# A change to a kernel

A Trainium2 kernel in Tile for eight cores. Each change is traced through the code before it is run; then its result is given, and at the end why.

## The inputs

From the reference program:

~~~python
D_MODEL = 1024
BATCH = 1
SEQ = 256
DEPTH = 2
MIX_WIDTH = D_MODEL
ATT_WIDTH = MIX_WIDTH // 2
FOURIER_WIDTH = MIX_WIDTH - ATT_WIDTH
N_HEADS = 8
HEAD_DIM = ATT_WIDTH // (2 * N_HEADS)
V_HEAD_DIM = 2 * HEAD_DIM
N_FGROUPS = 4
FGROUP_DIM = FOURIER_WIDTH // N_FGROUPS
IN_COLS = 3 * ATT_WIDTH + FOURIER_WIDTH
D_FF = ((8 * D_MODEL + 3 * 256 - 1) // (3 * 256)) * 256
Q_BLOCK = 128
LN_EPS = 1e-5
SUBLN_EPS = 1e-5
ALPHA = (2.0 * DEPTH) ** 0.25
BETA = (8.0 * DEPTH) ** -0.25
LAMBDA_STD = 0.1
DEPTH_2 = 1
N_ATTN_HEADS = 8
HEAD_DIM_2 = 64
ATTN_WIDTH = N_ATTN_HEADS * HEAD_DIM_2
N_CONV_GROUPS = 8
CONV_GROUP_DIM = 64
CONV_WIDTH = N_CONV_GROUPS * CONV_GROUP_DIM
CONV_KSIZE = 3
D_FF_2 = 2816
N_SUBLAYERS = 3
N_MOD = 3
EPS = 1e-6
FFN_RES_WEIGHT = 0.5
MIX_IN_WIDTH = 3 * CONV_WIDTH + 3 * ATTN_WIDTH + 2 * D_MODEL
_drawn_inputs = setup_float32
def setup_float32(seed=0):
    out = dict(first_inputs(seed))
    for name, value in second_inputs(seed + 1).items():
        if name != "x":
            out[name + "_2"] = value
    return out
def setup_float32(seed=0):
    import zlib
    import numpy as np
    out = dict(_drawn_inputs(seed))
    spreads = {}
    factors = {'ln_in_g': 4.515,
     'ln_in_b': 3.253,
     'lam_params': 4.548,
     'subln_g': 8.0,
     'b_f': 8.0,
     'ln1_g': 3.511,
     'ln1_b': 3.409,
     'ln2_g': 3.604,
     'ln2_b': 3.498,
     'norm1_g_2': 8.0,
     'norm2_g_2': 7.262,
     'b_merge_2': 8.0,
     'norm3_g_2': 64.0,
     'final_g_2': 7.961,
     'w_attn_out_2': 3.144}
    for name, (base, spread) in spreads.items():
        noise = np.random.default_rng([zlib.crc32(name.encode()), seed]).standard_normal(out[name].shape)
        drawn = base * np.exp(spread * noise) if base else spread * noise
        out[name] = __import__('jax').numpy.asarray(drawn.astype(out[name].dtype))
    for name, factor in factors.items():
        out[name] = (out[name] * factor).astype(out[name].dtype)
    return out
def setup_inputs():
    return {k: jnp.asarray(v).astype(jnp.bfloat16) for k, v in setup_float32(0).items()}
~~~

## The kernel

This version passes the check below. Parts that the changes do not touch are left out, as marked.

~~~python
import math
import numpy as np
import ml_dtypes
import concourse.bass as bass
from concourse import mybir
BF = mybir.dt.bfloat16
HF = mybir.dt.float16
F32 = mybir.dt.float32
I32 = mybir.dt.int32
ALU = mybir.AluOpType
ACT = mybir.ActivationFunctionType
AX = ("core_a", "core_b", "hbm")
ALPHA = 4.0 ** 0.25
NG = 2
N = 16
TG = 128
# ... lines 17 to 37 left out
def kernel(tc, ins, outs):
    nc = tc.nc
    out = outs[0]
    V, S, T, SY, GP = nc.vector, nc.scalar, nc.tensor, nc.sync, nc.gpsimd
# ... lines 42 to 54 left out
    for tb in range(2):
# ... lines 56 to 65 left out
    with tc.sbuf_pool(name="w", bufs=1) as wp, tc.sbuf_pool(name="a", bufs=2) as ap, tc.sbuf_pool(name="a1", bufs=1) as a1, \
            tc.psum_pool(name="ps", bufs=1) as pp:
        def wt(shape, name, dt=BF):
            return wp.tile(shape, dt, name=name)
        def ps_mm(shape, dt=F32):
            return pp.tile(shape, dt, tag="mm", bufs=4, name="psmm")
        def ps_y(shape, dt=F32):
# ... lines 73 to 80 left out
        S.dma_start(out=cb16[:], in_=cbm_d[:])
# ... lines 82 to 85 left out
        cm = wt([128, 9, 128], "cm", HF)
        S.dma_start(out=cm[:], in_=cmat_d[:])
        ident, i32, i16, i64, iahi, ialo = (cm[:, k] for k in range(6))
        C128, S128, maskneg = cm[:, 6], cm[:, 7], cm[:, 8]
        eps5 = wt([128, 1], "eps5", F32)
        eps6 = wt([128, 1], "eps6", F32)
# ... lines 92 to 109 left out
        win, wo, wg, wu, wd = {}, {}, {}, {}, {}
# ... lines 111 to 156 left out
        wf = wt([128, 2, 64], "wf")
# ... lines 158 to 218 left out
        def pump1(after=None):
# ... lines 220 to 225 left out
        def pump(us, after=None):
            while us > 0 and state["i"] < len(loads):
                us -= pump1(after)
        def pump_to(n, after=None):
# ... lines 230 to 233 left out
        def pv(c0):
            return P[:, c0:c0 + 8]
        def bc(a):
            return a.unsqueeze(2).to_broadcast([128, 8, N])
        def bcn(a):
            return a.unsqueeze(1).to_broadcast([128, 8, N])
# ... lines 240 to 249 left out
        with tc.collective(replica_groups=GROUPS, shared_outs=shared, sems=45) as cc, \
                tc.manual_schedule(engines={E.PE, E.Activation, E.DVE, E.Pool, E.SP}):
            semi = iter(cc.sems)
            def gather(dst, src, pat):
                s = next(semi)
                inc = cc.remote_dma_broadcast_einops(dst, src, remote_sem=s, repeat=pat)
                cc.wait_inc(s, inc, acquire=[dst])
            def ag_x(i, j, xb):
                gather(Xb[i][:, :, j, :], xb.rearrange("p c n -> p (c n)"), "R p f -> S p R f")
# ... lines 259 to 262 left out
            def rs(i, j, part):
                s = next(semi)
# ... lines 265 to 267 left out
            def warm(n):
                ps = ps_mm([128, 512])
                for _ in range(n):
                    T.matmul(ps[:], lhsT=wz[:, 0:128], rhs=wz[:], start=True, stop=True)
            def sumres(res):
                ps = ps_s([128, 8, N])
# ... lines 274 to 279 left out
            def sumr(i, j, st, ps=None):
                fresh = ps is None
                if fresh:
                    ps = ps_s([128, 8, N])
                o = ps[:].rearrange("p c n -> p (c n)")
                for r in range(8):
                    T.matmul(o, lhsT=st, rhs=Rb[i][j][:, r, :], start=(r == 0 and fresh), stop=(r == 7),
                             skip_group_check=True)
                return ps[:]
            def new_h():
                return ap.tile([128, 8, N], F32, name="h", bufs=6)
            def new_xb():
                return ap.tile([128, 8, N], HF, name="xb", bufs=6)
            def new_t():
# ... lines 294 to 301 stand in the diff
                return [st[:, k, :] for k in range(len(srcs))]
            def square(y):
                yb = ap.tile([128, 8, N], BF, name="yb1")
                S.activation(yb[:], y, ACT.Square)
                return yb
            def rinv(st, eps, k=0):
                n, w = st.shape
                r = ap.tile([n, w], F32, name="ln_r", bufs=4)
                S.activation(r[:], st, ACT.Ln, bias=eps[0:n, :])
                bias = {"bias": lnr[k][0:n, :]} if k else {}
                return r, S.activation(r[:], r[:], ACT.Exp, scale=-0.5, **bias)
            H = [None, None]
            def gpt(o, a, b, op):
                return GP.tensor_tensor(o, a, b, op)
            def split_h(j, t):
                hi, lo = new_xb(), new_xb()
                GP.tensor_copy(hi[:], t[:])
                gpt(lo[:], t[:], hi[:], ALU.subtract)
                H[j] = (hi[:], lo[:])
            def ln_first(ys, g, b, pumpB):
                ymr = []
                for j in range(NG):
                    y = ys[j]
                    yb2 = ap.tile([128, 2, 8, N], BF, name="yb2")
                    S.copy(yb2[:, 0], y)
                    S.activation(yb2[:, 1], y, ACT.Square)
                    stm, stq = mean8(yb2[:, 0])[0], mean8(yb2[:, 1])[0]
                    if j == 0:
                        warm(3)
                    m2 = ap.tile([128, N], F32, name="ln_m2")
                    S.activation(m2[:], stm, ACT.Square)
                    m = ap.tile([128, N], F32, name="ln_m")
                    S.copy(m[:], stm)
                    var = ap.tile([128, N], F32, name="ln_var")
                    V.scalar_tensor_tensor(var[:], stq, 1e-5, m2[:], ALU.add, ALU.subtract)
                    r = ap.tile([128, N], F32, name="ln_r", bufs=4)
                    S.activation(r[:], var[:], ACT.Ln)
                    S.activation(r[:], r[:], ACT.Exp, scale=-0.5)
                    t, xb = new_t(), new_xb()
                    tt(t[:], y, bcn(m[:]), ALU.subtract)
                    tt(t[:], t[:], bc(g), ALU.mult)
                    tt(t[:], t[:], bcn(r[:]), ALU.mult)
                    last = tt(xb[:], t[:], bc(b), ALU.add)
                    ag_x(0, j, xb[:])
                    if j == 1:
                        pump(pumpB, last)
                    ymr.append((t, xb))
# ... lines 349 to 351 left out
                for j in range(NG):
                    t, xb = ymr[j]
                    mh, = mean8(xb[:])
                    tt(t[:], t[:], bcn(mh), ALU.subtract)
                    gpt(t[:], t[:], bc(b), ALU.add)
                    split_h(j, t)
# ... lines 358 to 377 stand in the diff
                    if j == 1:
                        pump(pumpB, last)
                    tt(t[:], t[:], bcn(mg), ALU.subtract)
                    def post():
                        gpt(t[:], t[:], bcn(r[:]), ALU.mult)
                        gpt(t[:], t[:], bc(bcen), ALU.add)
                        split_h(j, t)
                    posts.append(post)
                posts = []
                def finish():
# ... lines 388 to 405 stand in the diff
                for c in range(8):
                    T.transpose(xt[j][:, c, :], xo[j][:, c * 128:(c + 1) * 128], cb16[0:16, 0, 0:16])
            P0 = wt([128, 16], "P0", F32)
            pt = ps_mm([128, 128], BF)
# ... lines 410 to 423 stand in the diff
                for l in range(2):
                    V.tensor_tensor(lp[:, l], lamr[:, l, 0::2], lamr[:, l, 1::2], ALU.mult)
                ls = wt([128, 4], "ls", F32)
                V.reduce_sum(ls[:], lp[:].rearrange("p l a d -> p (l a) d"), axis=mybir.AxisListType.X)
                S.activation(le[:], ls[:], ACT.Exp)
            def prep_lam2():
                for l in range(2):
                    li = 0.8 - 0.6 * math.exp(-0.3 * l)
                    V.scalar_tensor_tensor(neglam[l][:], le[:, 2 * l + 1:2 * l + 2], -li, le[:, 2 * l:2 * l + 1], ALU.add, ALU.subtract)
            PM = wt([128, 4], "PM", F32)
            def prep_pm():
                pt = ps_mm([128, 4], BF)
# ... lines 436 to 440 left out
            P16 = wt([128, 128], "P16", HF)
            P5 = wt([128, 48], "P5", F32)
            bcen = wt([128, 48], "bcen", F32)
            def prep_p():
                pt = ps_mm([128, 128], BF)
# ... lines 446 to 448 left out
                V.tensor_scalar(P5[:], P[:, 16:64], 2.0 ** -5, None, ALU.mult)
            def prep_p2():
                pm = ps_mm([128, 48])
                T.matmul(pm[:], lhsT=ones, rhs=P16[:, 32:80], start=True, stop=True)
                bm = wt([128, 6], "bm", F32)
                V.reduce_sum(bm[:], pm[:].rearrange("p (a c) -> p a c", c=8), axis=mybir.AxisListType.X)
                V.tensor_tensor(bcen[:].rearrange("p (a c) -> p a c", c=8), P[:, 32:80].rearrange("p (a c) -> p a c", c=8),
                                bm[:].unsqueeze(2).to_broadcast([128, 6, 8]), ALU.subtract)
# ... lines 457 to 460 left out
            def csum(key, w):
                n = w.shape[0]
                cacc[key] = wt([n, 1], f"cacc{len(cacc)}", F32)
                center_sum(w, cacc[key][:])
            def csub(key, w, eng):
                acc, b = cacc[key][:], w.bitcast(BF)
                if eng is S:
                    S.mul(acc, acc, -1.0 / 1024)
                    S.activation(w, b, ACT.Identity, bias=acc)
                elif eng is GP:
                    GP.tensor_scalar(acc, acc, 1.0 / 1024, None, ALU.mult)
                    GP.tensor_tensor(w, b, acc.to_broadcast([w.shape[0], 1024]), ALU.subtract)
                else:
                    V.tensor_scalar(acc, acc, 1.0 / 1024, None, ALU.mult)
                    V.tensor_scalar(w, b, acc, None, ALU.subtract)
            NB = 64
            def bias_mm(pb, cols, v):
                for k, (get, n) in cols:
                    for c in range(8):
                        T.matmul(pb[0:n, k, :], lhsT=get(c), rhs=v[:, c:c + 1].to_broadcast([128, NB]), start=(c == 0), stop=(c == 7))
            Bf = {}
            def ffn_bias(l, v, half):
                w = (wg, wu)[half][l]
                pb = ps_mm([128, 3, NB])
                bias_mm(pb, [(m, (lambda c, m0=m0, mf=mf: w[c // 2][:, c % 2, m0:m0 + mf], mf)) for m, (m0, mf) in enumerate(MF)], v)
                B = ap.tile([128, 3], F32, name=f"Bf{half}")
                V.tensor_copy(B[:, 0:2], pb[:, 0:2, 0])
                V.tensor_copy(B[0:96, 2:3], pb[0:96, 2:3, 0])
                Bf[l, half] = B
            def nat(a, j):
                return a.rearrange("p (s j n) -> p s j n", s=8, j=2)[:, :, j, :]
            def proj1(ps, w, X, ncol, j):
                for c in range(8):
                    m = T.matmul(nat(ps, j), lhsT=w[:, c, 0:ncol], rhs=X[:, :, j, c * N:(c + 1) * N],
                                 start=(c == 0), stop=(c == 7))
                return m
            BANKS = ((0, 4), (4, 6), (6, 8))
            def part_mm(srcs, ws, allocs):
                ys = [al([128, c1 - c0, TG]) for al, (c0, c1) in zip(allocs, BANKS)]
                last = len(srcs) - 1
                for y, (c0, c1) in zip(ys, BANKS):
                    for m in range(len(srcs)):
                        for c in range(c0, c1):
                            T.matmul(y[:, c - c0, :], lhsT=ws[m][:, c * 128:(c + 1) * 128], rhs=srcs[m],
                                     start=(m == 0 and c == c0), stop=(m == last), skip_group_check=True)
                return ys
            def part_send(i, j, ys):
                part = ap.tile([128, 8, 8, N], HF, name="part", tag="part", bufs=2)
                for y, (c0, c1), cp in zip(ys, BANKS, (S.copy, V.tensor_copy, S.copy)):
                    last = cp(part[:, :, c0:c1, :], y[:].rearrange("p c (s n) -> p s c n", s=8))
                rs(i, j, part[:].rearrange("p s c n -> p s (c n)"))
                if j == 1:
                    pump(GAP.get(i, 0.0), last)
                return last
            GAP = {0: 1.4, 2: 1.4, 5: 1.4}
            YA, YB = (ps_y, ps_y, ps_s), (ps_mm, ps_mm, ps_mm)
# ... lines 517 to 523 stand in the diff
                            T.matmul(ps[0:mf, m, :].rearrange("p (s n) -> p s n", s=8), lhsT=w[c // 2][:, c % 2, m0:m0 + mf],
                                     rhs=X[:, :, j, c * N:(c + 1) * N], start=(c == 0), stop=(c == 7))
                def scale_r(t, ps, j, ms, k):
                    n = ms.stop - ms.start
                    V.tensor_tensor(t[0:k, ms], ps[0:k, ms], rows(i, j)[0:k].unsqueeze(1).to_broadcast([k, n, TG]), ALU.mult)
                def silu1(g, j):
                    t = ap.tile([128, 3, TG], F32, name="tg")
                    gc = ap.tile([128, 3, TG], F32, name="gc")
                    for ms, k in MS:
                        scale_r(t, g, j, ms, k)
                        for m in range(ms.start, ms.stop):
                            V.tensor_scalar(gc[0:k, m], t[0:k, m], bg[0:k, m:m + 1], -40.0, ALU.add, ALU.max)
                    for ms, k in MS:
                        S.activation(gc[0:k, ms], gc[0:k, ms], ACT.Exp, scale=-1.0)
                    for ms, k in MS:
                        S.activation(gc[0:k, ms], gc[0:k, ms], ACT.Ln, bias=one1[0:k, :])
                    for ms, k in MS:
                        S.activation(gc[0:k, ms], gc[0:k, ms], ACT.Exp, scale=-1.0, bias=lns[0:k, :])
                    return gc, t
                def silu2(gct):
                    gc, t = gct
                    for ms, k in MS:
                        n = ms.stop - ms.start
                        gpt(t[0:k, ms], t[0:k, ms], bg[0:k, ms].unsqueeze(2).to_broadcast([k, n, TG]), ALU.add)
# ... lines 548 to 553 stand in the diff
                        scale_r(t, u, j, ms, k)
                        for m in range(ms.start, ms.stop):
# ... lines 556 to 562 stand in the diff
                if fin:
# ... lines 564 to 577 stand in the diff
                    csub(("o", 1), wo[1][:], GP)
                aB = glu(cB, uB, 1)
                ysA = part_mm(aA, wdl, YA)
                part_send(i, 0, ysA)
                ysB = part_mm(aB, wdl, YB)
                part_send(i, 1, ysB)
            bt = wt([128, 80], "bt", F32)
            ca = wt([128, 8], "ca", HF)
            mo = wt([128, 9], "mo", F32)
# ... lines 587 to 589 left out
            sh16 = wt([128, 3, 8], "sh16", HF)
            gG = [wt([128, 8], f"gG{k}", F32) for k in range(3)]
            Gs = [wt([128, 8], f"Gs{k}", F32) for k in range(3)]
            def ada_in():
                pt = ps_mm([128, 128], BF)
                T.transpose(pt[:, 0:72], brow[0:72, :], cb16[0:72, 0, 0:72])
                T.transpose(pt[:, 72:80], crow[0:8, :], cb16[0:8, 0, 0:8])
                V.tensor_copy(bt[:], pt[:, 0:80])
                ct = wt([128, 8], "ct", F32)
                V.tensor_scalar(ct[:], bt[:, 72:80], -40.0, None, ALU.max)
                S.activation(ct[:], ct[:], ACT.Exp, scale=-1.0)
                V.tensor_scalar(ct[:], ct[:], 1.0, None, ALU.add)
                V.reciprocal(ct[:], ct[:])
                V.tensor_tensor(ca[:], ct[:], bt[:, 72:80], ALU.mult)
            def ada_mm(ms):
                pm = ps_mm([128, len(ms), NB])
                for k, m in enumerate(ms):
# ... lines 607 to 613 stand in the diff
                for k in range(3):
                    V.scalar_tensor_tensor(Gm[k][:], mod[:, 3 * k + 1], 1.0, pv(80 + 8 * k), ALU.add, ALU.mult)
                for k in range(3):
                    V.tensor_scalar(Gs[k][:], Gm[k + 1][:] if k < 2 else pv(104), 2.0 ** -8, None, ALU.mult)
                    V.tensor_tensor(gG[k][:], gatem[k], Gs[k][:], ALU.mult)
            Bm1 = wt([128, 3], "Bm1", F32)
            def mix_bias(k0, k1):
                pb = ps_mm([128, 3, NB])
                wqv, wk, wuu = win[1]
                bias_mm(pb, [(k, (lambda c, w=w: w[:, c, :], n)) for k, (w, n) in enumerate(((wk, 64), (wqv, 128), (wuu, 128)))][k0:k1],
                        P16[:, 64:72])
                if k0 == 0:
                    V.tensor_copy(Bm1[0:64, 0:1], pb[0:64, 0:1, 0])
                    V.tensor_copy(Bm1[:, 1:2], pb[:, 1:2, 0])
                else:
                    V.tensor_copy(Bm1[:, 2:3], pb[:, 2:3, 0])
            def mix1(hop, l, Bm=None, fin=None):
                X = Xb[hop]
                wqv, wk, wuu = win[l]
                pss = [[ps_y([128, 256]) for _ in range(2)], [ps_s([128, 256]) for _ in range(2)]]
                pqv, pk, pu = ps_mm([128, 256]), ps_mm([64, 256]), ps_mm([128, 256])
                qT = a1.tile([64, 256], HF, name="qT")
                kT = a1.tile([64, 256], HF, name="kT")
                vT = a1.tile([128, 256], HF, name="vT")
                uT = a1.tile([128, 256], HF, name="uT")
                tk, tq, tu = (a1.tile([n, 256], F32, name=f"t{k}") for k, n in (("k", 64), ("q", 128), ("u", 128)))
# ... lines 640 to 652 stand in the diff
                        scaled(tk, pk, j)
                        S.activation(nat(kT[:], j), nat(tk[:], j), ACT.Identity, bias=Bm[0:64, 0:1])
                        scaled(tq, pqv, j)
                        V.tensor_scalar(nat(qT[:], j), nat(tq[0:64], j), Bm[0:64, 1:2], qscale, ALU.add, ALU.mult)
                        if j == 0:
                            scaled(tu, pu, j)
                for qb in range(2):
                    for cp in range(2):
                        T.matmul(pss[qb][cp][:], lhsT=ident, rhs=sd[:, qb, :], start=True, stop=False,
                                 skip_group_check=True)
                if l == 0:
                    proj1(pu[:], wuu, X, 128, 0)
                    S.mul(qT[:], pqv[0:64, :], qscale)
# ... lines 666 to 673 stand in the diff
                                 rhs=kT[32 * cp:32 * cp + 32, :], start=False, stop=True, skip_group_check=True)
                proj1(pu[:], wuu, X, 128, 1)
                mx = a1.tile([128, 4], F32, name="mx")
                sm = a1.tile([128, 4], F32, name="sm")
                e = a1.tile([128, 2, 2, 256], HF, name="e", tag="u1")
                D = a1.tile([128, 4, 128], HF, name="D", tag="u2")
                rr = a1.tile([128, 4], F32, name="rr")
                for qb in range(2):
                    for cp in range(2):
                        ix = qb * 2 + cp
                        V.tensor_reduce(out=mx[:, ix:ix + 1], in_=pss[qb][cp][:], axis=mybir.AxisListType.X, op=ALU.min)
                        S.activation(e[:, qb, cp, :], pss[qb][cp][:], ACT.Exp, bias=mx[:, ix:ix + 1], scale=-1.0,
# ... lines 686 to 704 stand in the diff
                        for cp in range(2):
                            T.matmul(pas[qb][:, kb, :], lhsT=e[:, qb, cp, kb * 128:(kb + 1) * 128],
                                     rhs=D[:, 2 * qb + cp, :], start=(cp == 0), stop=(cp == 1))
                def dscale(eng, k):
                    if k % 2:
                        V.tensor_scalar(D[:, k, :], ident, rr[:, k:k + 1], neglam[l][:], ALU.mult, ALU.mult)
                    elif eng is V:
                        V.tensor_scalar(D[:, k, :], ident, rr[:, k:k + 1], None, ALU.mult)
                    else:
                        S.mul(D[:, k, :], ident, rr[:, k:k + 1])
                V.reciprocal(rr[:, 0:2], sm[:, 0:2])
# ... lines 716 to 728 stand in the diff
                V.tensor_copy(v[:], pvt[:])
# ... lines 730 to 738 stand in the diff
                qs = [slice(0, 128), slice(128, 256)]
                pos = [ps_mm([64, 128]) for _ in range(2)]
                for qb in range(2):
                    for kb in range(2):
                        T.matmul(pos[qb][:], lhsT=v[:, kb, :], rhs=aT[:, qb, kb, :], start=(kb == 0), stop=(kb == 1))
                    S.activation(osq[:, qs[qb]], pos[qb][:], ACT.Square)
                psts = [ps_s([64, 128]) for _ in range(2)]
                pf2 = ps_y([128, 256])
                k = 0
                for ab in range(2):
                    for tb in range(2):
                        T.matmul(pf2[64:128, :], lhsT=uab[:, tb, ab * 64:(ab + 1) * 64], rhs=cs[:, 2 * ab + tb, :],
                                 start=(k == 0), stop=(k == 3))
                        k += 1
                for qb in range(2):
                    T.matmul(psts[qb][:], lhsT=cb16[0:64, 1, 0:64], rhs=osq[:, qs[qb]], start=True, stop=True)
                    S.activation(orr[:, qs[qb]], psts[qb][:], ACT.Ln, scale=16.0, bias=eps5[0:64, :])
# ... lines 756 to 761 stand in the diff
                S.activation(af[64:128, :], pf2[64:128, :], ACT.Identity, bias=PM[64:128, l:l + 1])
# ... lines 763 to 788 stand in the diff
            def ln_rms_hop(i):
                res = [sumres(h) for h in H]
# ... lines 791 to 830 stand in the diff
                if fill0:
                    fill0()
                hs = [None, None]
                def head(j):
                    ps = sumr(i, j, st)
                    t, xb, h = new_t(), new_xb(), new_h()
                    tt(t[:], ps, bc(gG[k - 1][:]), ALU.mult)
                    tt(xb[:], t[:], HG[j][:], ALU.add)
                    ag_x(i + 1, j, xb[:])
                    t = new_t()
# ... lines 841 to 848 stand in the diff
                    h = H[j]
                    def post():
                        HG[j] = new_h()
                        gpt(HG[j][:], h, bc(Gs[k][:]), ALU.mult)
                    posts.append(post)
                posts = []
                def finish():
# ... lines 856 to 870 stand in the diff
            def mixer_bias(ks):
                pb = ps_mm([128, 5, NB])
                ws = (wmC, wmB, wmA, wmGa, wmGb)
                bias_mm(pb, [(k, (lambda c, w=ws[k]: w[:, c, :], 128)) for k in ks], sh16[:, 1])
                if ks[0] == 0:
                    V.tensor_copy(Bm2[:, 0:3], pb[:, 0:3, 0])
                else:
                    V.tensor_tensor(Bm2[:, 3:5], pb[:, 3:5, 0], P[:, 112:114], ALU.add)
            fin = rms_hop(4, i16, 1, 6.5, True, None, lambda: mixer_bias((0, 1, 2)))
            X = Xb[5]
            pz = [ps_y([128, 128]), ps_y([128, 256])]
            T.matmul(pz[0][:], lhsT=ident, rhs=maskneg, start=True, stop=False, skip_group_check=True)
            T.matmul(pz[1][:, 128:256], lhsT=ident, rhs=maskneg, start=True, stop=False, skip_group_check=True)
            pqv, pkc, pcc = ps_mm([128, 256]), ps_mm([128, 256]), ps_mm([128, 256])
            tk, tq, tc_ = (a1.tile([128, 256], F32, name=f"t{k}") for k in ("k2", "q", "u"))
            qT = a1.tile([64, 256], HF, name="qT")
            kT = a1.tile([64, 256], HF, name="kT")
            for j in range(NG):
                proj1(pkc[:], wmC, X, 128, j)
                proj1(pqv[:], wmB, X, 128, j)
                if j == 0:
                    fin()
                proj1(pcc[:], wmA, X, 128, j)
                for t, ps in ((tk, pkc), (tq, pqv), (tc_, pcc)):
# ... lines 895 to 897 left out
                    elif t is tq:
                        V.tensor_scalar(nat(qT[:], j), nat(tq[0:64], j), Bm2[0:64, 1:2], 0.125, ALU.add, ALU.mult)
            mixer_bias((3, 4))
            vT = a1.tile([128, 256], HF, name="vT")
            T.matmul(pz[1][:], lhsT=qT[:, 128:256], rhs=kT[:, :], start=False, stop=True, skip_group_check=True)
            T.matmul(pz[0][:], lhsT=qT[:, 0:128], rhs=kT[:, 0:128], start=False, stop=True, skip_group_check=True)
            V.tensor_scalar(vT[64:128, :], tq[64:128], Bm2[64:128, 1:2], None, ALU.add)
# ... lines 905 to 915 left out
            for z, p, _, n in zs:
# ... lines 917 to 943 left out
            pvt = ps_mm([128, 2, 64], HF)
            for tb in range(2):
                T.transpose(pvt[:, tb, :], vT[64:128, tb * 128:(tb + 1) * 128], cm[64:128, 0, 64:128])
            v = a1.tile([128, 2, 64], HF, name="v")
            S.copy(v[:], pvt[:])
            warm(4)
            pat1, pat0 = ps_mm([128, 256], HF), ps_mm([128, 128], HF)
            aT2 = ap.tile([128, 384], HF, name="aT2", bufs=1)
            for b in (1, 2):
                T.transpose(pat1[:, (b - 1) * 128:b * 128], aa[:, b * 128:(b + 1) * 128], ident)
            T.transpose(pat0[:], aa[:, 0:128], ident)
            V.tensor_copy(aT2[:, 128:384], pat1[:])
            S.copy(aT2[:, 0:128], pat0[:])
            po = ps_mm([128, 256])
# ... lines 958 to 960 left out
            S.copy(af[64:128, :], po[64:128, :])
# ... lines 962 to 964 left out
            def gate_clamp(k):
                for j in range(NG):
                    V.tensor_tensor(nat(sg[k][:], j), nat(pgs[k][:], j), Rr[5 % 4][:, j], ALU.mult)
                V.tensor_scalar(sg[k][:], sg[k][:], Bm2[:, 3 + k:4 + k], -40.0, ALU.add, ALU.max)
            gate_clamp(1)
            V.scalar_tensor_tensor(yc[:], vp[:, 2:258], P[0:64, 116:117], yc[:], ALU.mult, ALU.add)
            last = V.tensor_tensor(af[0:64, :], yc[:], cb[:], ALU.mult)
            gather(Mb[0:64], af[0:64, :], "R p f -> S p R f")
            pump(2.5, last)
# ... lines 974 to 978 left out
            def branch(k, p0, j):
                py = ps_mm([128, 8, N])
                for r in range(8):
                    T.matmul(py[:], lhsT=wca[p0:p0 + 64, r, :], rhs=nat(Mb[p0:p0 + 64, r, :], j), start=(r == 0), stop=(r == 7))
                mt = ap.tile([128, 8, N], F32, name=f"m{k}")
# ... lines 984 to 986 left out
            mgs = []
            for j in range(NG):
                ma = branch(0, 0, j)
                mg = ap.tile([128, 8, N], HF, name="mg")
                V.tensor_tensor(mg[:], ma[:], mbs[j][:], ALU.add)
                mgs.append(mg)
# ... lines 993 to 999 stand in the diff
                t, h, xf = new_t(), new_h(), ap.tile([128, N, 4, 2], HF, name="xf")
                tt(t[:], ps, bc(gatem[2]), ALU.mult)
                tt(h[:], t[:], H[j], ALU.add)
                yb = square(h[:])
                yield
                t = new_t()
                tt(t[:], ps, bc(gG[2][:]), ALU.mult)
                tt(xf[:].rearrange("p n c b -> p (c b) n"), t[:], HG[j][:], ALU.add)
                yield
                st = ps_mm([64, N])
                for c in range(8):
                    T.matmul(st[:], lhsT=ones[:, 0:64], rhs=yb[:, c], start=(c == 0), stop=(c == 7))
                vc, junk = ap.tile([64, 1], F32, name="vcol"), ap.tile([64, N], F32, name="junk")
                V.tensor_tensor_reduce(out=junk[:], in0=st[:], in1=pick[:], scale=1.0, scalar=1e-6, op0=ALU.mult,
                                       op1=ALU.add, accum_out=vc[:])
                pt = ps_mm([64, 2, 128], HF)
                for b in range(2):
                    T.transpose(pt[:, b, :], xf[:, :, :, b].rearrange("p n c -> p (n c)"), ident)
                r = ap.tile([64, 1], F32, name="rcol")
                GP.tensor_tensor(r[:], vc[:], mhalf[0:64, :], ALU.pow)
                yield
# ... lines 1021 to 1023 left out
                yield
            a, b = final(0), final(1)
            for ch in (a, a, b, a, b, b, a, b):
                next(ch)
        for j in range(NG):
            SY.dma_start(out=out[0].rearrange("(s j n) (c d) -> j (n c) s d", s=8, j=2, c=4)[j], in_=Ob[:, j])
~~~

## The check

Each version is built for the chip and then run in the instruction-level simulator with its race detector on. The run must end, and the outputs must be finite and agree with the reference within bounds. A version can fail by a data race, a semaphore race, a deadlock, NaN or inf, wrong values, a read of memory that it has not written, or a refusal by the build. The simulator fills memory that was never written with NaN and refuses most reads of bytes that still belong to an earlier tile. Tile gives a tile its slot at its first write; tiles of one tag take their slots in the order in which the code first writes them, while other ready work may be reordered; a deadlock over slots is found when the kernel is built. The race detector takes semaphore waits and drains, with what follows from them, as order. Queue order serves between TensorE's matmuls and transposes, except in the row-tile case below; on another engine it does not order a compute instruction's write after an earlier compute instruction's read, whatever the distance. It also counts as data races, when nothing orders them, two engines on one PSUM bank and 32-partition quadrant, reads included; two matmuls from different row tiles of one tiling mode into one bank and quadrant; and two Pool instructions in which different Q7 cores both read or both write the same 16 partitions, the cores being counted from each operand's start partition. A wait on an engine's compute instruction covers its earlier compute instructions. Most reads of SBUF or PSUM bytes last written under another tensor's name are refused, padding included.

## Change 1, to the kernel above

~~~diff
--- before.py
+++ after.py
@@ -294,8 +294,8 @@
                 return ap.tile([128, 8, N], F32, name="hc", bufs=4)
             def tt(o, a, b, op):
                 return V.tensor_tensor(o, a, b, op)
-            def mean8(*srcs):
-                st = ps_mm([128, len(srcs), N])
+            def mean8(*srcs, tag=ps_mm):
+                st = tag([128, len(srcs), N])
                 for k, src in enumerate(srcs):
                     for c in range(8):
                         T.matmul(st[:, k, :], lhsT=ones, rhs=src[:, c], start=(c == 0), stop=(c == 7))
@@ -358,20 +358,20 @@
             def ln_hop(i, st, g, bcen, pumpB, seq, fill0=None, fill1=None, cen=None):
                 res = [sumres(h) for h in H]
                 if cen is not None:
-                    center_a(cen)
+                    csum(("d", cen, 0), wd[cen][0])
                 if fill0:
                     fill0()
                 hs = [None, None]
                 def head(j):
                     y = sumr(i, j, st, res[j])
-                    xb, t = new_xb(), new_t()
+                    xb = new_xb()
                     tt(xb[:], y, bc(g), ALU.mult)
                     ag_x(i + 1, j, xb[:])
-                    tt(t[:], y, bc(g), ALU.mult)
-                    hs[j] = (xb, t, y)
+                    hs[j] = [xb, new_t(), y, square(y)]
+                def keep(j):
+                    tt(hs[j][1][:], hs[j][2], bc(g), ALU.mult)
                 def tail(j):
-                    xb, t, y = hs[j]
-                    yb = square(y)
+                    xb, t, y, yb = hs[j]
                     st, mg = mean8(yb[:], xb[:])
                     r, last = rinv(st, eps5, 5)
                     ag_r(i + 1, j, r[:])
@@ -388,18 +388,20 @@
                     tail(1)
                     for p in posts:
                         p()
-                if seq:
-                    head(0)
-                    fill1()
-                    head(1)
-                    tail(0)
-                    return finish
                 head(0)
                 head(1)
+                keep(0)
+                keep(1)
                 tail(0)
+                if seq:
+                    fill1()
+                    return finish
+                fill1()
                 finish()
                 if cen is not None:
-                    csub(("d", cen, 1), wd[cen][1], V)
+                    csum(("d", cen, 1), wd[cen][1])
+                    for k in range(2):
+                        csub(("d", cen, k), wd[cen][k], V)
             pump_to(n_start)
             xt = [pp.tile([128, 8, N], BF, tag="s", bufs=2, name="pss") for _ in range(NG)]
             for j in range(NG):
@@ -410,14 +412,15 @@
             T.transpose(pt[:, 0:16], prow0[:], cb16[0:16, 0, 0:16])
             V.tensor_copy(P0[:], pt[:, 0:16])
             ln_first([x[:] for x in xt], P0[:, 0:8], P0[:, 8:16], 11.5)
-            AB = [wt([128, 128], f"AB{l}", HF) for l in range(2)]
+            ABt = wt([128, 2, 128], "AB", HF)
+            AB = [ABt[:, l] for l in range(2)]
             neglam, subg = [wt([128, 1], f"nl{l}", F32) for l in range(2)], [wt([64, 1], f"sg{l}", F32) for l in range(2)]
             def prep_ab():
+                p = ps_mm([128, 2, 2, 64])
                 for l in range(2):
-                    p = ps_mm([128, 2, 64])
-                    T.matmul(p[:, 0], lhsT=C128, rhs=wf[:, l], start=True, stop=True)
-                    T.matmul(p[:, 1], lhsT=S128, rhs=wf[:, l], start=True, stop=True)
-                    S.copy(AB[l][:], p[:].rearrange("p a b -> p (a b)"))
+                    T.matmul(p[:, l, 0], lhsT=C128, rhs=wf[:, l], start=True, stop=True)
+                    T.matmul(p[:, l, 1], lhsT=S128, rhs=wf[:, l], start=True, stop=True)
+                return lambda: S.copy(ABt[:], p[:].rearrange("p l a b -> p l (a b)"))
             le = wt([128, 4], "le", F32)
             def prep_lam():
                 lp = wt([128, 2, 2, 32], "lp", F32)
@@ -517,7 +520,7 @@
             def ffn(i, l, cen=None, fin=None):
                 X = Xb[i]
                 lns = lnsc[1 if l == "b" else 0]
-                bg, bu = Bf[l, 0], Bf[l, 1]
+                bg = Bf[l, 0]
                 def mms(ps, w, j):
                     for m, (m0, mf) in enumerate(MF):
                         for c in range(8):
@@ -548,6 +551,7 @@
                     for ms, k in MS:
                         gpt(gc[0:k, ms], t[0:k, ms], gc[0:k, ms], ALU.mult)
                 def glu(gct, u, j):
+                    bu = Bf[l, 1]
                     gc, t = gct[0], ap.tile([128, 3, TG], F32, name="tu_")
                     act = ap.tile([128, 3, TG], HF, name="act")
                     for ms, k in MS:
@@ -556,7 +560,7 @@
                             V.scalar_tensor_tensor(act[0:k, m], t[0:k, m], bu[0:k, m:m + 1], gc[0:k, m], ALU.add, ALU.mult)
                     return [act[0:mf, m, :] for m, (_, mf) in enumerate(MF)]
                 wdl = wd[l]
-                gA, gB, uA, uB = (ps_mm([128, 3, TG]) for _ in range(4))
+                gA = ps_mm([128, 3, TG])
                 if cen is not None:
                     center_b(cen)
                 mms(gA, wg[l], 0)
@@ -564,14 +568,17 @@
                     fin()
                 cA = silu1(gA, 0)
                 silu2(cA)
+                gB = ps_mm([128, 3, TG])
                 mms(gB, wg[l], 1)
                 cB = silu1(gB, 1)
                 if cen is not None:
                     csub(("d", cen, 2), wd[cen][2], V)
                 if l == 0:
                     csum(("o", 1), wo[1][:])
+                uA = ps_mm([128, 3, TG])
                 mms(uA, wu[l], 0)
                 aA = glu(cA, uA, 0)
+                uB = ps_mm([128, 3, TG])
                 mms(uB, wu[l], 1)
                 silu2(cB)
                 if l == 0:
@@ -607,7 +614,7 @@
                     for c in range(8):
                         T.matmul(pm[:, k, :], lhsT=wada[c // 2][:, c % 2, m * 128:(m + 1) * 128],
                                  rhs=ca[:, c:c + 1].to_broadcast([128, NB]), start=(c == 0), stop=(c == 7))
-                V.tensor_copy(mo[:, ms[0]:ms[-1] + 1], pm[:, :, 0])
+                return lambda: V.tensor_copy(mo[:, ms[0]:ms[-1] + 1], pm[:, :, 0])
             def ada_out():
                 V.tensor_tensor(mod[:].rearrange("p a c -> p (a c)"), Ab[:].rearrange("p r m -> p (r m)"), bt[:, 0:72], ALU.add)
                 V.tensor_copy(sh16[:], mod[:, 0::3])
@@ -640,13 +647,11 @@
                 qscale = -(32.0 ** -0.5)
                 def scaled(t, ps, j):
                     V.tensor_tensor(nat(t[:], j), nat(ps[:], j), Rr[hop % 4][0:t.shape[0], j], ALU.mult)
-                if l == 1:
-                    ada_in()
                 for j in range(NG):
                     proj1(pk[:], wk, X, 64, j)
+                    proj1(pqv[:], wqv, X, 128, j)
                     if j == 0 and fin:
                         fin()
-                    proj1(pqv[:], wqv, X, 128, j)
                     if l == 1:
                         if j == 0:
                             proj1(pu[:], wuu, X, 128, j)
@@ -666,8 +671,6 @@
                     V.tensor_copy(kT[:], pk[:])
                     csum(("o", 0), wo[0][:])
                     prep_lam()
-                else:
-                    mix_bias(2, 3)
                 for qb in range(2):
                     for cp in range(2):
                         T.matmul(pss[qb][cp][:], lhsT=qT[32 * cp:32 * cp + 32, qb * 128:(qb + 1) * 128],
@@ -686,19 +689,10 @@
                                      accum_out=sm[:, ix:ix + 1])
                 if l == 0:
                     csub(("o", 0), wo[0][:], GP)
-                    V.tensor_copy(vT[64:128, :], pqv[64:128, :])
                     prep_lam2()
                 else:
-                    scaled(tu, pu, 1)
-                    V.tensor_scalar(vT[64:128, :], tq[64:128], Bm[64:128, 1:2], None, ALU.add)
-                pvt = ps_mm([128, 2, 64], HF)
-                for tb in range(2):
-                    T.transpose(pvt[:, tb, :], vT[64:128, tb * 128:(tb + 1) * 128], cm[64:128, 0, 64:128])
-                if l == 0:
-                    prep_ab()
-                else:
-                    ada_mm(range(0, 3))
-                pas = [ps_mm([128, 2, 128]) for _ in range(2)]
+                    adac = ada_mm(range(0, 3))
+                pas = [ps_mm([128, 2, 128])]
                 aT = a1.tile([128, 2, 2, 128], HF, name="aT", tag="u3")
                 def pa_mm(qb):
                     for kb in range(2):
@@ -716,13 +710,27 @@
                 dscale(V, 0)
                 dscale(V, 1)
                 pa_mm(0)
+                if l == 1:
+                    scaled(tu, pu, 1)
+                    V.tensor_scalar(vT[64:128, :], tq[64:128], Bm[64:128, 1:2], None, ALU.add)
+                else:
+                    V.tensor_copy(vT[64:128, :], pqv[64:128, :])
+                    V.tensor_copy(uT[:], pu[:])
+                pvt = ps_mm([128, 2, 64], HF)
+                for tb in range(2):
+                    T.transpose(pvt[:, tb, :], vT[64:128, tb * 128:(tb + 1) * 128], cm[64:128, 0, 64:128])
+                if l == 0:
+                    abc = prep_ab()
+                pas.append(ps_mm([128, 2, 128]))
                 V.reciprocal(rr[:, 2:4], sm[:, 2:4])
                 dscale(S, 2)
                 dscale(V, 3)
                 pa_mm(1)
                 if l == 0:
-                    S.copy(uT[:], pu[:])
+                    abc()
                 else:
+                    adac()
+                    adac = ada_mm(range(3, 6))
                     S.activation(uT[:], tu[:], ACT.Identity, bias=Bm[:, 2:3])
                 V.tensor_copy(aT[:, 0], pas[0][:])
                 v = a1.tile([128, 2, 64], HF, name="v")
@@ -730,9 +738,11 @@
                 S.copy(aT[:, 1], pas[1][:])
                 pf = ps_mm([128, 2, 128])
                 for tb in range(2):
-                    T.matmul(pf[:, tb, :], lhsT=uT[:, tb * 128:(tb + 1) * 128], rhs=AB[l][:], start=True, stop=True)
+                    T.matmul(pf[:, tb, :], lhsT=uT[:, tb * 128:(tb + 1) * 128], rhs=AB[l], start=True, stop=True)
                 uab = a1.tile([128, 2, 128], HF, name="uab")
                 V.tensor_copy(uab[:], pf[:])
+                if l == 1:
+                    adac()
                 af = a1.tile([128, 256], HF, name="af")
                 osq = a1.tile([64, 256], BF, name="osq")
                 orr = a1.tile([64, 256], F32, name="orr")
@@ -756,6 +766,8 @@
                 if l == 0:
                     prep_pm()
                     prep_p()
+                else:
+                    adac = ada_mm(range(6, 9))
                 for qb in range(2):
                     S.activation(orr[:, qs[qb]], orr[:, qs[qb]], ACT.Exp, scale=-0.5)
                     V.scalar_tensor_tensor(af[0:64, qs[qb]], pos[qb][:], subg[l][:], orr[:, qs[qb]], ALU.mult, ALU.mult)
@@ -763,26 +775,22 @@
                 if l == 0:
                     ln_bias(0, 0)
                 else:
-                    ada_mm(range(3, 9))
+                    adac()
                     gather(Ab[:], mo[:], "R p f -> S p R f")
                 ysA = part_mm([nat(af[:], 0)], [wo[l][:]], YA)
                 part_send(hop, 0, ysA)
                 ysB = part_mm([nat(af[:], 1)], [wo[l][:]], YB)
                 part_send(hop, 1, ysB)
-            def center_a(l):
-                for k in range(2):
-                    csum(("d", l, k), wd[l][k])
-                csub(("d", l, 0), wd[l][0], V)
             def center_b(l):
                 csum(("d", l, 2), wd[l][2])
             def ln_bias(l, half):
                 ffn_bias(l, P16[:, 32 + 8 * l:40 + 8 * l], half)
             mix1(0, 0)
-            ln_hop(0, ident, P5[:, 0:8], bcen[:, 0:8], 6.8, False, lambda: [prep_p2(), ln_bias(0, 1)], cen=0)
+            ln_hop(0, ident, P5[:, 0:8], bcen[:, 0:8], 6.8, False, prep_p2, lambda: ln_bias(0, 1), cen=0)
             ffn(1, 0, 0)
-            fin = ln_hop(1, i32, P5[:, 32:40], bcen[:, 32:40], 9.0, True, None, lambda: mix_bias(0, 2))
+            fin = ln_hop(1, i32, P5[:, 32:40], bcen[:, 32:40], 9.0, True, ada_in, lambda: mix_bias(0, 3))
             mix1(2, 1, Bm1, fin)
-            ln_hop(2, ident, P5[:, 8:16], bcen[:, 8:16], 7.5, False, lambda: [ln_bias(1, k) for k in range(2)], cen=1)
+            ln_hop(2, ident, P5[:, 8:16], bcen[:, 8:16], 7.5, False, lambda: ln_bias(1, 0), lambda: ln_bias(1, 1), cen=1)
             ada_out()
             ffn(3, 1, 1)
             HG = [None, None]
@@ -791,40 +799,47 @@
                 gGl, bGl = wt([128, 8], "gGl", F32), wt([128, 8], "bGl", F32)
                 tt(gGl[:], pv(56), Gm[0][:], ALU.mult)
                 tt(bGl[:], pv(72), Gm[0][:], ALU.mult)
-                def chain(j):
+                c = [{}, {}]
+                def first(j):
                     y = sumr(i, j, i32, res[j])
                     yb = square(y)
-                    t, t2, xb, h = new_t(), new_t(), new_xb(), new_h()
+                    t, t2 = new_t(), new_t()
                     tt(t[:], y, bc(gGl[:]), ALU.mult)
                     tt(t2[:], y, bc(pv(56)), ALU.mult)
-                    yield
-                    r, _ = rinv(mean8(yb[:])[0], eps5)
-                    yield
-                    tt(t[:], t[:], bcn(r[:]), ALU.mult)
-                    tt(xb[:], t[:], bc(bGl[:]), ALU.add)
+                    c[j] = dict(t=t, t2=t2, r=rinv(mean8(yb[:], tag=ps_y)[0], eps5)[0])
+                def tr(j, k):
+                    tt(c[j][k][:], c[j][k][:], bcn(c[j]["r"][:]), ALU.mult)
+                def send(j):
+                    xb = new_xb()
+                    tt(xb[:], c[j]["t"][:], bc(bGl[:]), ALU.add)
                     ag_x(i + 1, j, xb[:])
-                    yield
-                    tt(t2[:], t2[:], bcn(r[:]), ALU.mult)
-                    tt(h[:], t2[:], bc(pv(72)), ALU.add)
-                    yb2 = square(h[:])
-                    yield
-                    r2, last = rinv(mean8(yb2[:])[0], eps6)
+                def hval(j):
+                    h = new_h()
+                    tt(h[:], c[j]["t2"][:], bc(pv(72)), ALU.add)
+                    H[j] = h[:]
+                    c[j]["q"] = square(h[:])
+                def second(j):
+                    r2, last = rinv(mean8(c[j]["q"][:], tag=ps_y)[0], eps6)
                     ag_r(i + 1, j, r2[:])
                     if j == 1:
                         pump(8.0, last)
-                    H[j] = h[:]
-                    yield
                     HG[j] = new_h()
-                    gpt(HG[j][:], h[:], bc(Gs[0][:]), ALU.mult)
-                    yield
-                a, b = chain(0), chain(1)
-                for k, ch in enumerate((a, a, a, b, a, b, b, b, a, a)):
-                    next(ch)
-                    if k in (7, 8):
-                        ffn_bias("a", sh16[:, 0], k - 7)
+                    gpt(HG[j][:], H[j], bc(Gs[0][:]), ALU.mult)
+                first(0)
+                tr(0, "t")
+                send(0)
+                first(1)
+                tr(0, "t2")
+                tr(1, "t")
+                hval(0)
+                send(1)
+                tr(1, "t2")
+                hval(1)
+                ffn_bias("a", sh16[:, 0], 0)
+                second(0)
                 def finish():
-                    next(b)
-                    next(b)
+                    second(1)
+                    ffn_bias("a", sh16[:, 0], 1)
                 return finish
             fin = ln_rms_hop(3)
             def rms_hop(i, st, k, pumpB, seq, fill0=None, fill1=None):
@@ -841,8 +856,9 @@
                     tt(t[:], ps, bc(gatem[k - 1]), ALU.mult)
                     tt(h[:], t[:], H[j], ALU.add)
                     H[j] = h[:]
+                    hs[j] = square(h[:])
                 def tail(j):
-                    r, last = rinv(mean8(square(H[j])[:])[0], eps6, 8)
+                    r, last = rinv(mean8(hs[j][:])[0], eps6, 8)
                     ag_r(i + 1, j, r[:])
                     if j == 1:
                         pump(pumpB, last)
@@ -856,15 +872,12 @@
                     tail(1)
                     for p in posts:
                         p()
-                if seq:
-                    head(0)
-                    fill1()
-                    head(1)
-                    tail(0)
-                    return finish
                 head(0)
                 head(1)
                 tail(0)
+                fill1()
+                if seq:
+                    return finish
                 finish()
             ffn(4, "a", fin=fin)
             Bm2 = wt([128, 5], "Bm2", F32)
@@ -993,7 +1006,7 @@
             for j in range(NG):
                 ys = part_mm([mgs[j][:]], [wout[:]], YA if j == 0 else YB)
                 part_send(5, j, ys)
-            rms_hop(5, ident, 2, 6.0, False, lambda: [ffn_bias("b", sh16[:, 2], k) for k in range(2)])
+            rms_hop(5, ident, 2, 6.0, False, lambda: ffn_bias("b", sh16[:, 2], 0), lambda: ffn_bias("b", sh16[:, 2], 1))
             ffn(6, "b")
             def final(j):
                 ps = sumr(6, j, i64)
~~~

### Trace

1. Hunks in order.
- `mean8` takes the PSUM allocator as `tag`.
- `ln_hop`: one `csum` before `fill0`; `head` sends, then squares; `keep` scales `t`; `fill1` runs after `tail(0)` on both paths; both `csub`s move after `finish`.
- `AB` becomes one tile `ABt` [128,2,128]; `prep_ab` uses one PSUM tile and returns its copy.
- `ffn`: `bu` is looked up in `glu`; gA, gB, uA, uB are allocated one by one (tag "mm", 4 slots).
- `ada_mm` returns its copy as a closure.
- `mix1`: `ada_in` and `mix_bias(2, 3)` removed; pqv projection before `fin()`; vT, pvt, uT and the pas tiles reordered; `ada_mm` in three triples.
- `center_a` removed; the calls of `ln_hop` change, with `mix_bias(0, 3)` as `fill1` of hop 1.
- `ln_rms_hop` and `rms_hop` are reordered; the hop 5 bias is split.

2. `mean8` and `ln_hop`. `hs[j] = [xb, new_t(), y, square(y)]` is unpacked as four in `tail`, and `keep(j)` writes `hs[j][1]` before `tail(0)` subtracts from it. Both `keep`s precede `tail(0)`. The tag "yb1" has the pool's two buffers and two squares are live. No missing writer there.

3. Is `csub` still after `csum`? For cen=0, `csum(("d", cen, 0), ...)` runs at the top, `csum(("d", cen, 1), ...)` after `finish()`, then the loop k=0,1 subtracts. Part 2 goes by `center_b` and the `csub` inside `ffn`. All three parts are centred before `part_mm(aA, wdl, YA)`.

4. `prep_ab`: `p[:, l, 0]` is [128,64] fp32; four such regions are 1024 bytes, one bank. Each group is a single matmul with `start=True`, which per the Trainium skill's page on PSUM clears bits of the bank, not data, so finished regions keep their values. `abc()` copies [128,2,128] into `ABt`, and this comes before `lhsT=uT..., rhs=AB[l]`. `AB[l]` is already an access pattern, and `[:]` was dropped at its use.

5. Slots of "mm" in `mix1(0, 0)`. First writes: pk, pqv, pu, pas0 fill four. pvt needs pk's slot, freed by `V.tensor_copy(kT[:], pk[:])`. The `prep_ab` tile needs pqv's, last read by `V.tensor_copy(vT[64:128, :], pqv[64:128, :])`, issued before it. pas1 needs pu's, last read by `V.tensor_copy(uT[:], pu[:])`, also before it. These reads, and what stands ahead of them in VectorE's order, wait only on earlier work, so no cycle forms.

6. The same for `mix1(2, 1, Bm1, fin)`. Sequence: ada_in pt, mean8 of tail(0), mix_bias pb, pk, pqv, mean8 of tail(1), pu, ada pm. pqv follows pt, read by `V.tensor_copy(bt[:], pt[:, 0:80])`; the second mean8 follows the first, whose readers sit in `tail(0)`; pu follows pb, copied inside `mix_bias`. pm(0..2) follows the second mean8, whose readers sit in `fin()`. pas0, pvt and pas1 then follow pk, pqv and pu; the scaled reads of pk and pqv precede them, and pu's last read `scaled(tu, pu, 1)` is issued before `pas.append(ps_mm(...))`. The second `ada_mm(range(3, 6))` comes after `adac()` frees the first. No slot deadlock shows.

7. `ada_in` moved to `fill0` of hop 1 writes `bt` and `ca`, both before the first `ada_mm`. Columns of `mo`: 0:3, 3:6, 6:9, each by its own `adac()` before `gather(Ab[:], mo[:], ...)`. The first closure binds its own `ms` and `pm`, so rebinding `adac` is harmless.

8. Who writes `Bm1[:, 2:3]` now? The body of `mix_bias` is not in the diff:
`if k0 == 0:` writes `V.tensor_copy(Bm1[0:64, 0:1], pb[0:64, 0:1, 0])` and `V.tensor_copy(Bm1[:, 1:2], pb[:, 1:2, 0])`;
`else:` writes `V.tensor_copy(Bm1[:, 2:3], pb[:, 2:3, 0])`.
Before, there were two calls: (0, 2) took the first branch and (2, 3) the second. Now there is one, `mix_bias(0, 3)`, with k0 = 0. Its matmuls do run k=0,1,2 and pb's third column is filled in PSUM, but only the first branch executes. Column 2 of the SBUF tile is not copied.

9. Could another line write it? `Bm1 = wt([128, 3], "Bm1", F32)` only allocates; there is no memset on it in the printed lines. The removed `else: mix_bias(2, 3)` in `mix1` was the sole caller reaching the second branch. No unchanged line inside `mix1` writes it.

10. Is it read? In `mix1` for l == 1: `S.activation(uT[:], tu[:], ACT.Identity, bias=Bm[:, 2:3])` with Bm = Bm1, 128 partitions × 4 bytes. So the third fp32 of every partition is read with no write behind it. Fresh memory holds NaN; bytes from an older tile would be refused. If the read went through, NaN would enter uT, then pf, uab, pf2 and af.

11. The rest, briefly. `ffn`: `Bf[l, 1]` for "a" is set in `finish()`, called by `fin()` before `glu`; for 0, 1 and "b" it is set in `fill1` before `ffn`. `ln_rms_hop`: `first` sets r before `tr`; `hval(j)` sets `H[j]` and "q" before `second(j)`; `mean8` on `ps_y` passes a shape that fits one bank. `rms_hop`: `hs[j] = square(h[:])` before `tail(j)`. No earlier fault shows in these.

12. Weighing: no build deadlock or earlier race was found in the printed lines. The unwritten bias column is certain on every schedule, and is met in the second mixer layer. The forecast is a read of never-written memory, with NaN as its consequence if the read itself is not stopped.

Verdict before the run: it reads memory that it has not written, or goes out of bounds (chance of passing: 3 in 100).

### Result

The version read memory that it had not written, or went out of bounds.

~~~text
concourse.bass_interp.WorkerFailure: Worker process crashed during simulation: 1 (exit code 1), 2 (exit code 1), 3 (exit code 1), 4 (exit code 1), 5 (exit code 1), 6 (exit code 1), 7 (exit code 1), 8 (exit code 1)
Worker 1 raised RuntimeError: Attempt to read data for sbuf tensor Bm1_423 (id: 144) accessed memory that's uninitialized
(The other workers' errors are in this exception's `raised`, and on stderr.)
~~~

## Trying a fix

Steps 8 to 10 found this fault: the message's "Bm1_423" is `Bm1`, whose column 2 is left unwritten by `mix_bias(0, 3)` and read as `bias=Bm[:, 2:3]` in `mix1(2, 1, Bm1, fin)`. Worker 1's message gives no column. Testing `k1` restores the copy.

~~~diff
--- before.py
+++ after.py
@@ -633,5 +633,5 @@
                     V.tensor_copy(Bm1[0:64, 0:1], pb[0:64, 0:1, 0])
                     V.tensor_copy(Bm1[:, 1:2], pb[:, 1:2, 0])
-                else:
+                if k1 == 3:
                     V.tensor_copy(Bm1[:, 2:3], pb[:, 2:3, 0])
             def mix1(hop, l, Bm=None, fin=None):
~~~

With `k0` 0 and `k1` 3 both branches run, so all of `Bm1` that is read gets written from `pb`, whose third column the same call already fills. The copy adds one more VectorE reader of that PSUM tile, before `pu` takes its slot; no tile or space is added. The remaining risk is a second fault after `mix1(2, 1)`, in the reordered `ln_rms_hop`, `rms_hop` or bias calls, which the first run did not clear. A recount of their slots and writers shows none. Chance of passing: 80 in 100.

The patched version passed the check.

The run confirms that the missing copy was the whole failure; the patched version was not run on a chip. The patch cures the fault: column 2 gets the bias that `pb` already holds, and nothing of the change is given up. Another place to mend is the `fill1` of hop 1, which could call `mix_bias(0, 2)` and `mix_bias(2, 3)` one after the other; that form was not run.

## Why change 1 failed

Most reads need an earlier write to the same bytes under the same tile's name; the rule comes from the stated check and the message. Before the change the separate call `mix_bias(2, 3)` protected column 2.

On a chip (not run) the fault would matter too: nothing in the code puts the bias into that column, so whatever bytes lie there would be added to `uT` in its place.

The trace in hindsight. Step 8 decided it, and steps 9 and 10, on the writer and the reader, hold. Step 1 has one slip: it says that both `csub`s move after `finish`, but `csub(("d", cen, 1), wd[cen][1], V)` already stood there, and only that of part 0, from `center_a`, moved. Two recounts hold: 1024 bytes for the `prep_ab` tile, and one caller of the `else` branch before the change. Step 9 leaned on the left-out lines holding no other write to that column; the patched version adds a write of column 2 alone and passes, which agrees. Step 10 left open whether NaN or a refusal comes first: the read was stopped. The slot orders of steps 5 and 6 drew no deadlock at build, since the program reached simulation. The slot recounts, in the trace and in the try, see only the printed lines: the bodies of `ps_y`, `ps_s` and `center_sum` are left out. The trace named no second fault, and the patched version showed none.

To carry over. When two calls of a helper are merged into one with a wider range, run the helper's unchanged body with the new arguments, and check that every branch that stored part of the result is still reached before its reader.
